# A change to a kernel

A Trainium2 kernel in Tile for eight cores. Each change is traced through the code before it is run; then its result is given, and at the end why.

## The inputs

From the reference program:

~~~python
D_MODEL = 1024
BATCH = 1
SEQ = 1024
DEPTH = 1
CHUNK = 64
PLE_DIM = 256
EPS = 1e-6
LRU_WIDTH = D_MODEL // 2
LRU_BLOCKS = 8
LRU_BLOCK = LRU_WIDTH // LRU_BLOCKS
CONV_WIDTH = 4
LRU_C = 8.0
N_Q_HEADS = 8
N_KV_HEADS = 2
HEAD_DIM = 64
Q_GROUP = N_Q_HEADS // N_KV_HEADS
WINDOW = 128
WINDOW_CHUNKS = WINDOW // CHUNK
ATTN_WIDTH = N_Q_HEADS * HEAD_DIM
KV_WIDTH = N_KV_HEADS * HEAD_DIM
MIX_WIDTH = LRU_WIDTH + ATTN_WIDTH
IN_WIDTH = 2 * LRU_WIDTH + ATTN_WIDTH + 2 * KV_WIDTH
D_FF = 4 * D_MODEL
NEG_INF = -1e30
kernel_name = "hymba_rglru_swa_sink_alibi_block"
_drawn_inputs = setup_float32
def setup_float32(seed: int = 0) -> dict:
    key = jax.random.key(0)
    ks = jax.random.split(key, 24)
    f32 = jnp.float32
    def nrm(k, shape, scale):
        return jax.random.normal(k, shape, f32) * scale
    def gain(k, shape):
        return 1.0 + 0.05 * jax.random.normal(k, shape, f32)
    a0 = jax.random.uniform(ks[10], (DEPTH, LRU_WIDTH), f32, 0.9, 0.999)
    base = a0 ** (1.0 / LRU_C)
    lam = jnp.log(base) - jnp.log1p(-base)
    return {
        "x": nrm(ks[0], (BATCH, SEQ, D_MODEL), 1.0),
        "p": nrm(ks[1], (DEPTH, BATCH, SEQ, PLE_DIM), 1.0),
        "g_mix": gain(ks[2], (DEPTH, D_MODEL)),
        "w_in": nrm(ks[3], (DEPTH, D_MODEL, IN_WIDTH), D_MODEL ** -0.5),
        "w_conv": nrm(ks[4], (DEPTH, CONV_WIDTH, LRU_WIDTH), CONV_WIDTH ** -0.5),
        "b_conv": nrm(ks[5], (DEPTH, LRU_WIDTH), 0.02),
        "w_lru_a": nrm(ks[6], (DEPTH, LRU_BLOCKS, LRU_BLOCK, LRU_BLOCK), LRU_BLOCK ** -0.5),
        "b_lru_a": nrm(ks[7], (DEPTH, LRU_WIDTH), 0.02),
        "w_lru_i": nrm(ks[8], (DEPTH, LRU_BLOCKS, LRU_BLOCK, LRU_BLOCK), LRU_BLOCK ** -0.5),
        "b_lru_i": nrm(ks[9], (DEPTH, LRU_WIDTH), 0.02),
        "lru_lambda": lam,
        "sinks": nrm(ks[11], (DEPTH, N_Q_HEADS), 0.5),
        "g_lru_out": gain(ks[12], (DEPTH, LRU_WIDTH)),
        "g_attn_out": gain(ks[13], (DEPTH, ATTN_WIDTH)),
        "w_out": nrm(ks[14], (DEPTH, MIX_WIDTH, D_MODEL), MIX_WIDTH ** -0.5),
        "g_ffn": gain(ks[15], (DEPTH, D_MODEL)),
        "w_ff1": nrm(ks[16], (DEPTH, D_MODEL, D_FF), D_MODEL ** -0.5),
        "w_ff2": nrm(ks[17], (DEPTH, D_FF, D_MODEL), D_FF ** -0.5),
        "g_ple": gain(ks[18], (DEPTH, D_MODEL)),
        "w_ple_gate": nrm(ks[19], (DEPTH, D_MODEL, D_MODEL), D_MODEL ** -0.5),
        "w_ple_proj": nrm(ks[20], (DEPTH, PLE_DIM, D_MODEL), PLE_DIM ** -0.5),
        "g_final": gain(ks[21], (D_MODEL,)),
    }
def setup_float32(seed=0):
    import zlib
    import numpy as np
    out = dict(_drawn_inputs(seed))
    spreads = {}
    factors = {'b_lru_a': 21.369, 'b_lru_i': 8.0, 'g_ple': 25.929}
    for name, (base, spread) in spreads.items():
        noise = np.random.default_rng([zlib.crc32(name.encode()), seed]).standard_normal(out[name].shape)
        drawn = base * np.exp(spread * noise) if base else spread * noise
        out[name] = __import__('jax').numpy.asarray(drawn.astype(out[name].dtype))
    for name, factor in factors.items():
        out[name] = (out[name] * factor).astype(out[name].dtype)
    return out
def setup_inputs():
    return {k: jnp.asarray(v).astype(jnp.bfloat16) for k, v in setup_float32(0).items()}
~~~

## The kernel

This version passes the check below.

~~~python
import numpy as np
import ml_dtypes
import concourse.bass as bass
from concourse import mybir
from concourse.libnrt import PhysicalAddress, get_dma_mask_from_physical, logical_to_physical_core_id
from concourse.masks import make_identity
F32 = mybir.dt.float32
BF = mybir.dt.bfloat16
ALU = mybir.AluOpType
ACT = mybir.ActivationFunctionType
AX = mybir.AxisListType
POOL = mybir.EngineType.Pool
GROUPS = [list(range(8))]
EPS = 1e-6
def input_shard_spec():
    return {
        "p": (None, None, ("core_a", "core_b", "hbm"), None),
        "w_ff1": (None, None, "hbm"),
        "w_ff2": (None, "hbm", None),
    }
def _bias_table():
    q = np.arange(64)[:, None]
    k = np.arange(128)[None, :]
    dist = np.abs(64 + q - k).astype(np.float32)
    slopes = 2.0 ** (-np.arange(1, 9, dtype=np.float32))
    b = -slopes[:, None, None] * dist[None]
    tab = np.zeros((8, 2, 64, 8, 128), np.float32)
    b = b.reshape(4, 2, 64, 128).transpose(1, 0, 2, 3).reshape(8, 64, 128)
    tab[:] = b.transpose(1, 0, 2)[None, None]
    tab[0, 0, :, :, :64] = -1e30
    return tab.reshape(8, 128, 1024).astype(ml_dtypes.bfloat16)
def _rank_table():
    t = np.zeros((8, 128, 16), np.float32)
    for r in range(8):
        t[r, :, 0] = 0.0 if r == 0 else 1.0
        if r:
            t[r, :, 1 + r - 1] = 1.0
    return t
def kernel(tc, ins, outs):
    nc = tc.nc
    out = outs[0]
    V, S, G, T = nc.vector, nc.scalar, nc.gpsimd, nc.tensor
    bias_d = nc.inline_tensor(_bias_table(), name="bias_tab")
    rank_d = nc.inline_tensor(_rank_table(), name="rank_tab")
    pid = nc.partition_id()
    HAND = {mybir.EngineType.PE, mybir.EngineType.Activation, mybir.EngineType.DVE}
    with tc.sbuf_pool(name="sb", bufs=1) as sb, tc.psum_pool(name="ps", bufs=8) as ps, \
            tc.sbuf_pool(name="rlp", bufs=2) as rlp, tc.manual_schedule(engines=HAND):
        def st(name, shape, dt=F32, tag=None):
            return sb.tile(shape, dt, name=name, tag=tag or name)
        def bank(name, dt=F32):
            n = 512 if dt == F32 else 1024
            return ps.tile([128, n], dt, name=name, tag="bank")
        def bc(v, n, m):
            return v.unsqueeze(2).to_broadcast([128, n, m])
        def v2(ap):
            return ap.rearrange("p (c t) -> p c t", c=2)
        def v4(ap):
            return ap.rearrange("p (c t) -> p c t", c=4)
        cg = st("cg", [64, 128])
        hxr = st("hxr", [128, 8, 128], BF)
        pxr = st("pxr", [128, 8, 128], BF)
        ev = [st("ev%d" % i, [128, 7, 256], BF) for i in range(4)]
        x_in = ins["x"][0]
        xo = st("xo", [128, 1024], BF)
        xh = st("xh", [64, 1024], BF)
        nc.sync.dma_start(out=xo[:], in_=x_in[bass.ds(pid * 128, 128), :])
        nc.sync.dma_start(out=xh[:], in_=x_in[bass.ds((pid + 7) % 8 * 128 + 64, 64), :])
        C = {}
        def consts(tile, eng, names):
            row = 0
            for nm, n in names:
                if nm == "w_conv":
                    s_ = ins[nm][0].rearrange("t (c p) -> (t c) p", p=128)
                else:
                    s_ = ins[nm][0].rearrange("(k p) -> k p", p=128)
                eng.dma_start(out=tile[row:row + n, :], in_=s_)
                C[nm] = (tile, row, n)
                row += n
            return row
        cA = st("cA", [32, 128], BF)
        nA = consts(cA, S, (("g_mix", 8), ("w_conv", 16), ("b_conv", 4)))
        cB = st("cB", [16, 128], BF)
        cC = st("cC", [24, 128], BF)
        ones = st("ones", [128, 128], BF)
        V.memset(ones[:], 1.0)
        identf = st("identf", [128, 128])
        identb = st("identb", [128, 128], BF)
        identz = st("identz", [128, 512], BF)
        make_identity(nc, identf[:])
        G.tensor_copy(identb[:], identf[:])
        G.tensor_copy(identz[:, 0:128], identf[:])
        nB = consts(cB, G, (("lru_lambda", 4),))
        brow = st("brow", [1, 2, 512], BF)
        G.dma_start(out=brow[:, 0, :], in_=ins["b_lru_a"][0:1, :])
        G.dma_start(out=brow[:, 1, :], in_=ins["b_lru_i"][0:1, :])
        S.activation(ev[3][:].rearrange("p r f -> p (r f)").rearrange("p (a f) -> p a f", f=128), ones[:].unsqueeze(1).to_broadcast([128, 14, 128]), ACT.Copy, scale=0.0)
        wga = st("wga", [128, 4, 64], BF)
        wgi = st("wgi", [128, 4, 64], BF)
        S.dma_start(out=wga[:], in_=ins["w_lru_a"][0].rearrange("(c h) i o -> (h i) c o", h=2))
        sink = st("sink", [128, 8], BF)
        biast = st("biast", [128, 1024], BF)
        rk = st("rk", [128, 16])
        w_in_d = ins["w_in"][0].rearrange("(k p) n -> p k n", p=128)
        w_lx = st("w_lx", [128, 8, 512], BF)
        w_q = st("w_q", [128, 8, 512], BF)
        w_kv = st("w_kv", [128, 8, 256], BF)
        w_lg = st("w_lg", [128, 8, 512], BF)
        nc.sync.dma_start(out=w_lx[:], in_=w_in_d[:, :, 0:512])
        nc.sync.dma_start(out=rk[:], in_=rank_d[bass.ds(pid, 1), :, :].rearrange("o p f -> (o p) f"))
        nc.sync.dma_start(out=wgi[:], in_=ins["w_lru_i"][0].rearrange("(c h) i o -> (h i) c o", h=2))
        nc.sync.dma_start(out=w_kv[:], in_=w_in_d[:, :, 1536:1792])
        nc.sync.dma_start(out=w_lg[:], in_=w_in_d[:, :, 512:1024])
        nc.sync.dma_start(out=w_q[:], in_=w_in_d[:, :, 1024:1536])
        nc.sync.dma_start(out=biast[:], in_=bias_d[bass.ds(pid, 1), :, :].rearrange("o p f -> (o p) f"))
        nc.sync.dma_start(out=sink[:], in_=ins["sinks"][0:1, :].to_broadcast([128, 8]))
        nC = consts(cC, nc.sync, (("g_lru_out", 4), ("g_attn_out", 4), ("g_ffn", 8), ("g_ple", 8)))
        p_in = st("p_in", [128, 256], BF)
        w_pp = st("w_pp", [128, 2, 1024], BF)
        nc.sync.dma_start(out=p_in[:], in_=ins["p"][0, 0])
        nc.sync.dma_start(out=w_pp[:], in_=ins["w_ple_proj"][0].rearrange("(k p) n -> p k n", p=128))
        wo_a = st("wo_a", [128, 4, 1024], BF)
        wo_l = st("wo_l", [128, 4, 1024], BF)
        wo_d = ins["w_out"][0].rearrange("(k p) n -> p k n", p=128)
        w1 = [st("w1_%d" % i, [128, 8, 512], BF) for i in range(4)]
        w1_d = ins["w_ff1"][0].rearrange("(k p) n -> p k n", p=128)
        mhalf = st("mhalf", [128, 1])
        V.memset(mhalf[:], -0.5)
        V.memset(identz[:, 128:512], 0.0)
        bda = st("bda", [128, 4, 128], BF)
        bdi = st("bdi", [128, 4, 128], BF)
        V.memset(bda[:], 0.0)
        V.memset(bdi[:], 0.0)
        onz = st("onz", [1, 512], BF)
        V.memset(onz[:, 128:512], 0.0)
        V.memset(onz[:, 0:128], 1.0)
        onesf = st("onesf", [128, 128])
        V.memset(onesf[:], 1.0)
        zer = st("zer", [128, 128])
        V.memset(zer[:], 0.0)
        for i in range(2):
            V.memset(ev[i][:], 0.0)
        G.memset(ev[2][:], 0.0)
        wrm = bank("wrm")
        def warm(n, rhs):
            for _ in range(n):
                T.matmul(wrm[:, 0:rhs.shape[-1]], identb[:], rhs, start=True, stop=True)
        warm(9, identz[:])
        junk = st("junk", [128, 1024], BF)
        junk2 = st("junk2", [128, 512], BF)
        ss0 = st("ss0", [128, 2])
        ssh = st("ssh", [64, 2])
        r0 = st("r0", [128, 1])
        rh = st("rh", [64, 1])
        hT = st("hT", [128, 8, 192], BF)
        xn = st("xn", [128, 1024], BF)
        xnh = st("xnh", [64, 1024], BF)
        CC = {}
        def cv(nm):
            t_, a, n = C[nm]
            return CC[id(t_)][:, a:a + n]
        def rnorm(xt, np_, ss, r_):
            S.activation(junk[0:np_, 0:512], xt[:, 0:512], ACT.Square, accum_out=ss[:, 0:1])
            V.scalar_tensor_tensor(junk2[0:np_, :], xt[:, 512:1024], 1.0, xt[:, 512:1024], ALU.mult, ALU.mult, accum_out=ss[:, 1:2])
            V.tensor_scalar(r_[:], ss[:, 0:1], ss[:, 1:2], 1024 * EPS, ALU.add, ALU.add)
            G.tensor_tensor(r_[:], r_[:], mhalf[0:np_, :], ALU.pow)
        rnorm(xo, 128, ss0, r0)
        rnorm(xh, 64, ssh, rh)
        V.tensor_scalar(xn[:], xo[:], r0[:], 32.0, ALU.mult, ALU.mult)
        cps = bank("cps", BF)
        T.transpose(cps[:, 0:nA], cA[0:nA, :], identb[0:nA, 0:nA])
        T.transpose(cps[:, 32:32 + nB], cB[0:nB, :], identb[0:nB, 0:nB])
        ccA = st("ccA", [128, 32])
        ccB = st("ccB", [128, 16])
        CC[id(cA)] = ccA
        CC[id(cB)] = ccB
        t0 = [bank("t0a", BF), bank("t0b", BF)]
        for k in range(8):
            T.transpose(t0[k // 4][:, 128 * (k % 4):128 * (k % 4) + 128], xn[:, 128 * k:128 * k + 128], identb[:])
        V.tensor_copy(ccA[:, 0:nA], cps[:, 0:nA])
        V.tensor_copy(ccB[:, 0:nB], cps[:, 32:32 + nB])
        V.tensor_scalar(xnh[:], xh[:], rh[:], 32.0, ALU.mult, ALU.mult)
        t1 = bank("t1", BF)
        for k in range(8):
            T.transpose(t1[:, 64 * k:64 * k + 64], xnh[:, 128 * k:128 * k + 128], identb[0:64, 0:64])
        gab = [bank("gab%d" % i) for i in range(2)]
        H = [slice(0, 2), slice(2, 4)]
        def gate(hh, w, c):
            return gab[hh][:, 256 * w + 128 * c:256 * w + 128 * c + 128]
        for hh in range(2):
            for w in range(2):
                for c in range(2):
                    c4 = 2 * hh + c
                    if w == 0 and c == 0:
                        T.matmul(gab[hh][:], brow[0:1, w, 128 * c4:128 * c4 + 128], onz[:], start=True, stop=False, skip_group_check=True)
                    else:
                        T.matmul(gate(hh, w, c), brow[0:1, w, 128 * c4:128 * c4 + 128], ones[0:1, :], start=False, stop=False, skip_group_check=True)
        warm(1, identz[:])
        gm = cv("g_mix")
        lam = cv("lru_lambda")
        la0 = st("la0", [128, 4])
        la1 = st("la1", [128, 4])
        la2 = st("la2", [128, 4])
        la3 = st("la3", [128, 4])
        c8h = st("c8h", [128, 4])
        dmy = st("dmy", [128, 1])
        epsb = st("epsb", [128, 1])
        diag = st("diag", [128, 16, 128], BF)
        def mkdiag(c, eng):
            for t in range(4):
                eng.tensor_scalar(diag[:, 4 * t + c, :], identb[:], cv("w_conv")[:, 4 * t + c:4 * t + c + 1], None, ALU.mult)
        mkdiag(2, G)
        mkdiag(3, G)
        V.tensor_tensor(hT[:, 0:4, 64:192], v4(t0[0][:, 0:512]), bc(gm[:, 0:4], 4, 128), ALU.mult)
        for k in range(4, 8):
            S.activation(hT[:, k, 64:192], t0[1][:, 128 * (k - 4):128 * (k - 4) + 128], ACT.Copy, scale=gm[:, k:k + 1])
        V.tensor_scalar(la0[:], lam, -1.0, None, ALU.mult)
        V.tensor_tensor(la0[:], la0[:], lam, ALU.min)
        V.tensor_tensor(hT[:, :, 0:64], t1[:, 0:512].rearrange("p (k t) -> p k t", k=8), bc(gm, 8, 64), ALU.mult)
        S.activation(la1[:], la0[:], ACT.Exp)
        S.activation(la3[:], la1[:], ACT.Ln, bias=onesf[:, 0:1])
        S.activation(dmy[:], onesf[:, 0:1], ACT.Tanh)
        m4 = st("m4", [128, 4])
        V.tensor_scalar(m4[:], lam, 0.0, 4.0, ALU.min, ALU.mult)
        mkdiag(0, V)
        V.tensor_scalar(la2[:], la1[:], 1.0, None, ALU.add)
        dgs = [(diag[:, 4 * t + 1, :], cv("w_conv")[:, 4 * t + 1:4 * t + 2]) for t in range(4)]
        V.tensor_scalar(dgs[0][0], identb[:], dgs[0][1], None, ALU.mult)
        V.tensor_scalar(la2[:], la2[:], -1.0, 1e-30, ALU.add, ALU.add)
        V.tensor_scalar(dgs[1][0], identb[:], dgs[1][1], None, ALU.mult)
        V.reciprocal(la2[:], la2[:])
        V.tensor_scalar(dgs[2][0], identb[:], dgs[2][1], None, ALU.mult)
        V.tensor_tensor(la2[:], la2[:], la1[:], ALU.mult)
        V.tensor_scalar(dgs[3][0], identb[:], dgs[3][1], None, ALU.mult)
        with tc.collective(replica_groups=GROUPS, shared_outs=[cg[:], hxr[:], pxr[:]] + [e[:] for e in ev], sems=7) as cc:
            s_cg, s_hx, s_px, s_o0, s_o1, s_o2, s_o3 = cc.sems
            s_out = [s_o0, s_o1, s_o2, s_o3]
            lxb = st("lxb", [128, 4, 131], BF)
            lxp = [bank("lxp0"), bank("lxp1")]
            for hh in range(2):
                for c in range(2):
                    for k in range(8):
                        T.matmul(lxp[hh][:, 131 * c:131 * c + 131], w_lx[:, k, 128 * (2 * hh + c):128 * (2 * hh + c) + 128], hT[:, k, 61:192], start=(k == 0), stop=(k == 7))
            def lx_out(hh):
                V.tensor_copy(lxb[:, H[hh], :], v2(lxp[hh][:, 0:262]))
                V.tensor_scalar(lxb[:, H[hh], 0:3], lxb[:, H[hh], 0:3], rk[:, 0:1], None, ALU.mult)
            kvb = bank("kvb")
            def vproj(c):
                for k in range(8):
                    T.matmul(kvb[:, 192 + 128 * c:320 + 128 * c], hT[:, k, 64 * c:64 * c + 128], w_kv[:, k, 128:256], start=(k == 0), stop=(k == 7))
            cvb = [bank("cvb0"), bank("cvb1")]
            lxc = st("lxc", [128, 4, 128], BF)
            def conv(hh):
                for c in range(2):
                    for t in range(4):
                        T.matmul(cvb[hh][:, 128 * c:128 * c + 128], diag[:, 4 * t + 2 * hh + c, :], lxb[:, 2 * hh + c, t:t + 128], start=(t == 0), stop=(t == 3))
            def conv_out(hh):
                V.tensor_tensor(lxc[:, H[hh], :], v2(cvb[hh][:, 0:256]), bc(cv("b_conv")[:, H[hh]], 2, 128), ALU.add)
            def mkbd(bd, wg):
                for h in range(2):
                    V.tensor_copy(bd[64 * h:64 * h + 64, :, 64 * h:64 * h + 64], wg[64 * h:64 * h + 64])
            lx_out(0)
            V.scalar_tensor_tensor(la3[:], la3[:], 1e-30, la2[:], ALU.add, ALU.mult)
            mkbd(bda, wga)
            conv(0)
            vproj(0)
            lx_out(1)
            conv(1)
            V.scalar_tensor_tensor(c8h[:], la3[:], -4.0, m4[:], ALU.mult, ALU.add)
            conv_out(0)
            mkbd(bdi, wgi)
            conv_out(1)
            qT = st("qT", [128, 4, 128], BF)
            for hh in range(2):
                for w, bd in enumerate((bda, bdi)):
                    for c in range(2):
                        T.matmul(gate(hh, w, c), bd[:, 2 * hh + c, :], lxc[:, 2 * hh + c, :], start=False, stop=True, skip_group_check=True)
            lgb = bank("lgb")
            for c in range(4):
                for k in range(8):
                    T.matmul(lgb[:, 128 * c:128 * c + 128], w_lg[:, k, 128 * c:128 * c + 128], hT[:, k, 64:192], start=(k == 0), stop=(k == 7))
            for k in range(8):
                T.matmul(kvb[:, 0:192], w_kv[:, k, 0:128], hT[:, k, :], start=(k == 0), stop=(k == 7))
            vproj(1)
            ta = st("ta", [128, 4, 128])
            ti = st("ti", [128, 4, 128])
            la = st("la", [128, 4, 128])
            aa = st("aa", [128, 4, 128])
            th = st("th", [128, 4, 128])
            q2 = st("q2", [128, 4, 128])
            w_a = st("w_a", [128, 4, 128])
            bt = st("bt", [128, 4, 128])
            hl = st("hl", [128, 4, 128])
            ac = st("ac", [128, 4, 128])
            ab = st("ab", [128, 2, 4])
            kT = st("kT", [128, 192], BF)
            kTs = st("kTs", [128, 192], BF)
            vv = st("vv", [128, 2, 128], BF)
            for hh in range(2):
                S.activation(ta[:, H[hh], :], v2(gab[hh][:, 0:256]), ACT.Tanh, scale=0.5)
                V.scalar_tensor_tensor(la[:, H[hh], :], ta[:, H[hh], :], 1.0, bc(c8h[:, H[hh]], 2, 128), ALU.add, ALU.mult)
                S.activation(ti[:, H[hh], :], v2(gab[hh][:, 256:512]), ACT.Tanh, scale=0.5)
                G.tensor_tensor(bt[:, H[hh], :], ti[:, H[hh], :], lxc[:, H[hh], :], ALU.mult)
                G.tensor_tensor(bt[:, H[hh], :], bt[:, H[hh], :], lxc[:, H[hh], :], ALU.add)
            qb = bank("qb")
            ksb = bank("ksb")
            def qproj(j):
                for k in range(8):
                    T.matmul(qb[:, 128 * j:128 * j + 128], w_q[:, k, 128 * j:128 + 128 * j], hT[:, k, 64:192], start=(k == 0), stop=(k == 7))
            for hh in range(2):
                S.activation(aa[:, H[hh], :], la[:, H[hh], :], ACT.Exp)
                S.activation(th[:, H[hh], :], la[:, H[hh], :], ACT.Tanh, scale=-1.0)
                V.tensor_tensor(q2[:, H[hh], :], aa[:, H[hh], :], aa[:, H[hh], :], ALU.mult)
            for hh in range(2):
                V.scalar_tensor_tensor(w_a[:, H[hh], :], q2[:, H[hh], :], 1.0, th[:, H[hh], :], ALU.add, ALU.mult)
            V.tensor_copy(kT[:], kvb[:, 0:192])
            qproj(0)
            qproj(1)
            for g in range(2):
                T.matmul(ksb[64 * g:64 * g + 64, 0:192], identb[:, 64 - 64 * g:128 - 64 * g], kT[:], start=True, stop=True, skip_group_check=True)
            qproj(2)
            qproj(3)
            ptp = bank("ptp", BF)
            pT2 = st("pT2", [128, 2, 128], BF)
            for k in range(2):
                T.transpose(ptp[:, 128 * k:128 * k + 128], p_in[:, 128 * k:128 * k + 128], identb[:])
            for c in range(2):
                V.tensor_tensor_scan(ac[:, c, :], aa[:, c, :], zer[:], 1.0, ALU.mult, ALU.add)
            for hh in range(2):
                S.activation(w_a[:, H[hh], :], w_a[:, H[hh], :], ACT.Sqrt, scale=0.25)
            lgh = st("lgh", [128, 512], tag="ta")
            u = st("u", [128, 512], tag="th")
            S.activation(u[:], lgb[:], ACT.Square, scale=0.21145921592589)
            S.activation(lgh[:], lgb[:], ACT.Copy, scale=0.5)
            G.tensor_tensor(u[:], u[:], lgh[:], ALU.mult)
            G.tensor_tensor(u[:], u[:], lgh[:], ALU.add)
            S.activation(kTs[:], ksb[:, 0:192], ACT.Copy)
            S.activation(vv[:], v2(kvb[:, 192:448]), ACT.Copy)
            S.activation(qT[:], v4(qb[:]), ACT.Copy, scale=0.125)
            S.activation(pT2[:], v2(ptp[:, 0:256]), ACT.Copy)
            S.activation(dmy[:], onesf[:, 0:1], ACT.Tanh)
            sk = [bank("sc0"), bank("sc1")]
            def scores(g):
                T.matmul(sk[g][:], identb[:], biast[:, 512 * g:512 * g + 512], start=True, stop=False, skip_group_check=True)
                for j in range(4):
                    kk = kT if j // 2 == g else kTs
                    for c in range(2):
                        T.matmul(sk[g][64 * c:64 * c + 64, 128 * j:128 * j + 128], qT[64 * g:64 * g + 64, j, 64 * c:64 * c + 64],
                                 kk[64 * g:64 * g + 64, 64 * c:64 * c + 128], start=False, stop=True, skip_group_check=True)
            for hh in range(2):
                V.tensor_tensor(bt[:, H[hh], :], bt[:, H[hh], :], w_a[:, H[hh], :], ALU.mult)
            for c in range(4):
                V.tensor_tensor_scan(hl[:, c, :], aa[:, c, :], bt[:, c, :], 0.0, ALU.mult, ALU.add)
            for c in range(2, 4):
                V.tensor_tensor_scan(ac[:, c, :], aa[:, c, :], zer[:], 1.0, ALU.mult, ALU.add)
            V.tensor_copy(ab[:, 1, :], hl[:, :, 127])
            V.tensor_scalar(ab[:, 0, :], ac[:, :, 127], rk[:, 0:1], None, ALU.mult)
            S.activation(u[:], u[:], ACT.Tanh, scale=1.5957691216057308)
            scores(0)
            abp = bank("abp")
            T.transpose(abp[0:8, 0:128], ab[:].rearrange("p a c -> p (a c)"), identf[:])
            scores(1)
            mx = st("mx", [128, 8])
            den = st("den", [128, 8])
            skf = st("skf", [128, 8])
            pr = st("pr", [128, 8, 128])
            prn = st("prn", [128, 8, 128], BF)
            sinkr = sink[:].rearrange("p (j r) -> p r j", r=2)
            GS = [slice(0, 4), slice(4, 8)]
            def rowmax(g):
                V.tensor_tensor(mx[:, GS[g]], mx[:, GS[g]], sinkr[:, g, :], ALU.max)
                V.tensor_tensor(skf[:, GS[g]], sinkr[:, g, :], mx[:, GS[g]], ALU.subtract)
                V.tensor_scalar(mx[:, GS[g]], mx[:, GS[g]], -1.0, None, ALU.mult)
            abT = st("abT", [8, 128])
            V.tensor_reduce(mx[:, GS[0]], v4(sk[0][:]), AX.X, ALU.max)
            V.tensor_copy(abT[:], abp[0:8, 0:128])
            rowmax(0)
            inc = cc.remote_dma_broadcast_einops(cg[:], abT[:], remote_sem=s_cg, repeat="R p f -> S (R p) f")
            cc.wait_inc(s_cg, inc, acquire=[cg[:]])
            for t_, d_ in [(wo_l, wo_d[:, 0:4, :]), (wo_a, wo_d[:, 4:8, :])] + [(w1[i], w1_d[:, :, 512 * i:512 * i + 512]) for i in range(2)]:
                G.tensor_copy(t_[0:1, 0, 0:1], abT[0:1, 0:1])
                nc.sync.dma_start(out=t_[:], in_=d_)
            t_g = st("t_g", [128, 512], tag="q2")
            G.tensor_tensor(t_g[:], u[:], lgh[:], ALU.mult)
            G.tensor_tensor(t_g[:], t_g[:], lgh[:], ALU.add)
            cgp = bank("cgp")
            T.matmul(cgp[:, 0:64], cg[:], identf[0:64, 0:64].rearrange("p (r x) -> p x r", r=8), start=True, stop=True)
            cps3 = bank("cps3", BF)
            T.transpose(cps3[:, 0:nC], cC[0:nC, :], identb[0:nC, 0:nC])
            ccC = st("ccC", [128, 24])
            CC[id(cC)] = ccC
            pp = st("pp", [128, 1024], BF)
            ch = st("ch", [128, 32])
            cb = st("cb", [128, 4, 8])
            ca = st("ca", [128, 32])
            hin = st("hin", [128, 4])
            hc = st("hc", [128, 4, 128], tag="w_a")
            yl = st("yl", [128, 4, 128], BF)
            sql = st("sql", [128, 4, 128], BF)
            def exps(g):
                for h in range(4 * g, 4 * g + 4):
                    S.activation(pr[:, h, :], sk[g][:, 128 * (h % 4):128 * (h % 4) + 128], ACT.Exp, bias=mx[:, h:h + 1], accum_out=den[:, h:h + 1])
                    if h == 4 * g:
                        S.activation(skf[:, GS[g]], skf[:, GS[g]], ACT.Exp)
            def hcar(c):
                V.scalar_tensor_tensor(hc[:, c, :], ac[:, c, :], hin[:, c:c + 1], hl[:, c, :], ALU.mult, ALU.add)
            m1, s1, n1 = mx[:, GS[1]], skf[:, GS[1]], sinkr[:, 1, :]
            V.tensor_reduce(m1, v4(sk[1][:]), AX.X, ALU.max)
            V.tensor_copy(ca[:], cgp[:, 0:32])
            V.tensor_tensor(m1, m1, n1, ALU.max)
            V.tensor_tensor_scan(ch[:], ca[:], cgp[:, 32:64], 0.0, ALU.mult, ALU.add)
            V.tensor_tensor(s1, n1, m1, ALU.subtract)
            V.tensor_tensor(cb[:], ch[:].rearrange("p (c r) -> p c r", c=4), rk[:, 1:9].unsqueeze(1).to_broadcast([128, 4, 8]), ALU.mult)
            V.tensor_scalar(m1, m1, -1.0, None, ALU.mult)
            V.tensor_reduce(hin[:], cb[:], AX.X, ALU.add)
            exps(0)
            exps(1)
            V.tensor_tensor(den[:, GS[0]], den[:, GS[0]], skf[:, GS[0]], ALU.add)
            hcar(0)
            V.reciprocal(den[:, GS[0]], den[:, GS[0]])
            for c in range(1, 4):
                hcar(c)
            V.tensor_tensor(yl[:], hc[:], v4(t_g[:]), ALU.mult)
            S.activation(sql[:], yl[:], ACT.Square)
            V.tensor_tensor(den[:, GS[1]], den[:, GS[1]], skf[:, GS[1]], ALU.add)
            V.tensor_tensor(prn[:, GS[0], :], pr[:, GS[0], :], bc(den[:, GS[0]], 4, 128), ALU.mult)
            V.tensor_copy(ccC[:, 0:nC], cps3[:, 0:nC])
            V.reciprocal(den[:, GS[1]], den[:, GS[1]])
            ptb = [bank("ptb0", BF), bank("ptb1", BF)]
            pT = st("pT", [128, 8, 128], BF)
            ob = bank("ob")
            ob3 = v4(ob[:])
            def ptrans(g):
                for h in range(4 * g, 4 * g + 4):
                    T.transpose(ptb[g][:, 128 * (h % 4):128 * (h % 4) + 128], prn[:, h, :], identb[:])
                S.activation(pT[:, GS[g], :], v4(ptb[g][:, 0:512]), ACT.Copy)
            def pv(g):
                for c in range(2):
                    for kv in range(2):
                        T.matmul(ob3[64 * g:64 * g + 64, 2 * kv:2 * kv + 2, 64 * c:64 * c + 64], vv[:, c, 64 * kv:64 * kv + 64],
                                 pT[:, 4 * g + 2 * kv:4 * g + 2 * kv + 2, 64 * c:64 * c + 64], start=True, stop=True, skip_group_check=True)
            x1p = [None] * 4
            def x1c(m):
                return x1p[m // 2][:, 128 * (m % 2):128 * (m % 2) + 128]
            nrm = {}
            nbs = bank("nbs")
            x1p[:] = [bank("x1p%d" % i) for i in range(4)]
            nbe = bank("nbe")
            def ms_sum(col, sq):
                for j in range(4):
                    T.matmul(nbs[:, col:col + 1], sq[:, j, :], ones[:, 0:1], start=(j == 0), stop=(j == 3))
                c_ = st("msc%d" % col, [128, 1])
                V.tensor_scalar(c_[:], nbs[:, col:col + 1], 1.0 / 512, EPS, ALU.mult, ALU.add)
                G.tensor_tensor(c_[:], c_[:], mhalf[:], ALU.pow)
                nrm[col] = c_
            def ms_bc(col):
                dg = st("msd%d" % col, [128, 128], tag="dg")
                V.tensor_scalar(dg[:], identf[:], nrm[col][:], None, ALU.mult)
                T.matmul(nbe[:, 128 * col:128 * col + 128], onesf[:], dg[:], start=True, stop=True)
                return nbe[:, 128 * col:128 * col + 128].unsqueeze(1).to_broadcast([128, 2, 128])
            for i in range(4):
                T.matmul(x1p[i][:, 0:256], xo[:, 256 * i:256 * i + 128], identz[:, 0:256], start=True, stop=False, skip_group_check=True)
            for m in range(1, 8, 2):
                T.matmul(x1c(m), xo[:, 128 * m:128 * m + 128], identb[:], start=False, stop=False, skip_group_check=True)
            for _ in range(4):
                T.matmul(nbe[:], identb[:], identz[:], start=True, stop=True)
            ms_sum(0, sql)
            ylg = st("ylg", [128, 4, 128], BF)
            G.tensor_tensor(ylg[:], yl[:], bc(cv("g_lru_out"), 4, 128), ALU.mult)
            V.tensor_tensor(prn[:, GS[1], :], pr[:, GS[1], :], bc(den[:, GS[1]], 4, 128), ALU.mult)
            ptrans(0)
            ptrans(1)
            s_l = ms_bc(0)
            pv(0)
            yln = st("yln", [128, 4, 128], BF)
            for hh in range(2):
                V.tensor_tensor(yln[:, H[hh], :], ylg[:, H[hh], :], s_l, ALU.mult)
            pv(1)
            sqa = st("sqa", [128, 4, 128], BF)
            yag = st("yag", [128, 4, 128], BF)
            yan = st("yan", [128, 4, 128], BF, tag="sql")
            S.activation(sqa[:], ob3, ACT.Square)
            def wol(k):
                for m in range(8):
                    T.matmul(x1c(m), wo_l[:, k, 128 * m:128 * m + 128], yln[:, k, :], start=False, stop=False, skip_group_check=True)
            wol(0)
            ms_sum(1, sqa)
            V.tensor_tensor(yag[:], ob3, bc(cv("g_attn_out"), 4, 128), ALU.mult)
            wol(1)
            wol(2)
            s_a = ms_bc(1)
            wol(3)
            ppb = [bank("ppb0"), bank("ppb1")]
            for hf in range(2):
                for k in range(2):
                    T.matmul(ppb[hf][:], pT2[:, k, :], w_pp[:, k, 512 * hf:512 * hf + 512], start=(k == 0), stop=(k == 1))
                S.activation(pp[:, 512 * hf:512 * hf + 512], ppb[hf][:], ACT.Copy, scale=0.5)
            for hh in range(2):
                V.tensor_tensor(yan[:, H[hh], :], yag[:, H[hh], :], s_a, ALU.mult)
            for k in range(4):
                for m in range(8):
                    T.matmul(x1c(m), wo_a[:, k, 128 * m:128 * m + 128], yan[:, k, :], start=False, stop=(k == 3), skip_group_check=True)
            w2 = [st("w2_%d" % i, [128, 16, 256], BF, tag=(None, None, "wo_l", "wo_a")[i]) for i in range(4)]
            w2_d = ins["w_ff2"][0].rearrange("(m p) n -> p m n", p=128)
            w_g = [st("w_g%d" % i, [128, 4, 1024], BF, tag=("w_lx", "w_lg")[i]) for i in range(2)]
            wg_d = ins["w_ple_gate"][0].rearrange("(k p) n -> p k n", p=128)
            h2 = st("h2", [128, 8, 128], BF)
            sq1 = st("sq1", [128, 8, 128], BF, tag="prn")
            x1T = st("x1T", [128, 8, 128])
            gf = cv("g_ffn")
            for i in range(4):
                if i % 2 == 0:
                    V.tensor_tensor(h2[:, 2 * i:2 * i + 2, :], v2(x1p[i][:, 0:256]), bc(gf[:, 2 * i:2 * i + 2], 2, 128), ALU.mult)
                else:
                    for m in range(2 * i, 2 * i + 2):
                        S.activation(h2[:, m, :], x1c(m), ACT.Copy, scale=gf[:, m:m + 1])
            def pair_send(dst, src, sem):
                for arm in tc.SwitchCoreId([POOL], n=128):
                    pa_ = PhysicalAddress.from_phys(arm.pa.phys ^ 1)
                    m = get_dma_mask_from_physical(arm.pa.phys, arm.pa.phys ^ 1)
                    cc.remote_dma(dst, src, remote_sem=sem, pid=pa_.pnc, routing_id=pa_.rid, dma_engine_mask=m)
                cc.wait_inc(sem, 16, acquire=[dst])
            pair_send(hxr[:], h2[:], s_hx)
            gfin = st("gfin", [128, 1024], BF)
            gfin_d = ins["g_final"].rearrange("(o n) -> o n", o=1)
            def late(t, dst, src, after=None):
                G.tensor_copy(t, h2[0:1, 7, 0:1] if after is None else after)
                nc.sync.dma_start(out=dst, in_=src)
            for i in range(2, 4):
                late(w1[i][0:1, 0, 0:1], w1[i][:], w1_d[:, :, 512 * i:512 * i + 512])
            for i in range(4):
                late(w2[i][0:1, 0, 0:1], w2[i][:], w2_d[:, :, 256 * i:256 * i + 256])
            late(w_g[0][0:1, 0, 0:1], w_g[0][:], wg_d[:, 0:4, :])
            for i in (1, 3, 0, 2):
                S.activation(sq1[:, 2 * i:2 * i + 2, :], v2(x1p[i][:, 0:256]), ACT.Square)
            for i in (0, 2, 1, 3):
                V.tensor_copy(x1T[:, 2 * i:2 * i + 2, :], v2(x1p[i][:, 0:256]))
            af = st("af", [128, 2, 16, 128], BF, tag="w_q")
            r2 = st("r2", [128, 128])
            def bc4(ap):
                return ap.unsqueeze(1).to_broadcast([128, 4, 128])
            def ff1(src, who, ms):
                for m4 in ms:
                    b = bank("f1")
                    for mm in range(4):
                        for k in range(8):
                            T.matmul(b[:, 128 * mm:128 * mm + 128], w1[m4][:, k, 128 * mm:128 * mm + 128], src[:, k, :], start=(k == 0), stop=(k == 7))
                    if who == 0 and m4 == 0:
                        rb = bank("rb")
                        for m in range(8):
                            T.matmul(rb[:, 0:128], ones[:], sq1[:, m, :], start=(m == 0), stop=(m == 7))
                        V.tensor_scalar(r2[:], rb[:, 0:128], 1.0 / 1024, EPS, ALU.mult, ALU.add)
                        V.reciprocal(r2[:], r2[:])
                    rl = rlp.tile([128, 4, 128], BF, name="rl")
                    S.activation(rl[:], v4(b[:]), ACT.Relu)
                    dst = af[:, who, 4 * m4:4 * m4 + 4, :]
                    if who:
                        V.tensor_tensor(dst, rl[:], rl[:], ALU.mult)
                    else:
                        rq = rlp.tile([128, 4, 128], F32, name="rq")
                        V.tensor_tensor(rq[:], rl[:], rl[:], ALU.mult)
                        V.tensor_tensor(dst, rq[:], bc4(r2[:]), ALU.mult)
            ff1(h2, 0, (0, 1))
            ff1(hxr, 1, (0, 1, 2, 3))
            ff1(h2, 0, (2, 3))
            def ff2c(dst, m, who):
                for k in range(16):
                    T.matmul(dst, w2[m // 2][:, k, 128 * (m % 2):128 * (m % 2) + 128], af[:, who, k, :], start=(k == 0), stop=(k == 15))
            px = st("px", [128, 8, 128], BF, tag="q2")
            for hf in range(2):
                b = bank("fp")
                for mm in range(4):
                    ff2c(b[:, 128 * mm:128 * mm + 128], 4 * hf + mm, 1)
                S.activation(px[:, 4 * hf:4 * hf + 4, :], v4(b[:]), ACT.Copy)
            pair_send(pxr[:], px[:], s_px)
            late(w_g[1][0:1, 0, 0:1], w_g[1][:], wg_d[:, 4:8, :], px[0:1, 7, 0:1])
            late(gfin[0:1, 0:1], gfin[:], gfin_d.to_broadcast([128, 1024]), px[0:1, 7, 0:1])
            S.activation(dmy[:], r2[:, 0:1], ACT.Tanh)
            base = st("base", [128, 8, 128], tag="pr")
            for hf in range(2):
                sl = slice(4 * hf, 4 * hf + 4)
                V.tensor_tensor(base[:, sl, :], pxr[:, sl, :], bc4(r2[:]), ALU.mult)
                V.tensor_tensor(base[:, sl, :], base[:, sl, :], x1T[:, sl, :], ALU.add)
            x2b = st("x2b", [128, 8, 128], BF, tag="la")
            h3 = st("h3", [128, 8, 128], BF, tag="bt")
            sq3 = st("sq3", [128, 8, 128], BF, tag="aa")
            gp = cv("g_ple")
            gt = st("gt", [128, 1024], BF, tag="diag")
            x3 = st("x3", [128, 1024], BF, tag="x1T")
            u2 = st("u2", [128, 1024], BF, tag="w_pp")
            r3 = st("r3", [128, 1])
            t3 = [bank("t3a", BF), bank("t3b", BF)]
            b3 = bank("s3b")
            def post(m):
                T.matmul(b3[:, 0:1], sq3[:, m, :], ones[:, 0:1], start=(m == 0), stop=(m == 7))
                T.transpose(t3[m // 4][:, 128 * (m % 4):128 * (m % 4) + 128], x2b[:, m, :], identb[:])
            for m in range(8):
                b = bank("fo_")
                ff2c(b[:, 0:128], m, 0)
                V.tensor_tensor(x2b[:, m, :], b[:, 0:128], base[:, m, :], ALU.add)
                V.tensor_scalar(h3[:, m, :], x2b[:, m, :], gp[:, m:m + 1], None, ALU.mult)
                S.activation(sq3[:, m, :], x2b[:, m, :], ACT.Square)
                for j in ((), (), (), (), (0,), (1, 2), (3,), (4, 5))[m]:
                    post(j)
                if m == 6:
                    V.tensor_tensor(u2[:, 0:512], t3[0][:, 0:512], pp[:, 0:512], ALU.add)
            CS = [slice(0, 320), slice(320, 640), slice(640, 896), slice(896, 1024)]
            gbk = []
            for qq in range(4):
                b = bank("gb")
                n = CS[qq].stop - CS[qq].start
                for k in range(8):
                    if qq == 0 and k == 7:
                        post(6)
                        post(7)
                        V.tensor_scalar(r3[:], b3[:, 0:1], 1024 * EPS, 1.0 / 256, ALU.add, ALU.mult)
                        G.tensor_tensor(r3[:], r3[:], mhalf[:], ALU.pow)
                        V.tensor_tensor(u2[:, 512:1024], t3[1][:, 0:512], pp[:, 512:1024], ALU.add)
                    T.matmul(b[:, 0:n], h3[:, k, :], w_g[k // 4][:, k % 4, CS[qq]], start=(k == 0), stop=(k == 7))
                gbk.append(b[:, 0:n])
            fo = st("fo", [128, 1024], BF, tag="xn")
            x3g = st("x3g", [128, 1024], BF, tag="hl")
            s4 = st("s4", [128, 4])
            r4 = st("r4", [128, 1])
            r4p = st("r4p", [128, 1])
            def tanh_(qq):
                S.activation(gt[:, CS[qq]], gbk[qq], ACT.Tanh, scale=r3[:])
            def mix(qq):
                sl = CS[qq]
                V.tensor_tensor(gt[:, sl], gt[:, sl], pp[:, sl], ALU.mult)
                V.tensor_tensor(x3[:, sl], gt[:, sl], u2[:, sl], ALU.add)
            def ssq(qq, eng):
                if eng is S:
                    S.activation(junk[:, CS[qq]], x3[:, CS[qq]], ACT.Square, accum_out=s4[:, qq:qq + 1])
                else:
                    V.scalar_tensor_tensor(junk2[:, CS[qq].start - 512:CS[qq].stop - 512], x3[:, CS[qq]], 1.0, x3[:, CS[qq]], ALU.mult, ALU.mult, accum_out=s4[:, qq:qq + 1])
            def gmul(sl):
                V.tensor_tensor(x3g[:, sl], x3[:, sl], gfin[:, sl], ALU.mult)
            tanh_(0)
            mix(0)
            tanh_(1)
            ssq(0, S)
            gmul(CS[0])
            mix(1)
            tanh_(2)
            gmul(CS[1])
            mix(2)
            tanh_(3)
            ssq(1, S)
            ssq(2, V)
            mix(3)
            gmul(CS[2])
            ssq(3, V)
            V.tensor_scalar(r4p[:], s4[:, 0:1], s4[:, 1:2], 1024 * EPS, ALU.add, ALU.add)
            V.tensor_tensor(r4p[:], r4p[:], s4[:, 2:3], ALU.add)
            V.tensor_scalar(r4[:], s4[:, 3:4], r4p[:], 1.0 / 1024, ALU.add, ALU.mult)
            G.tensor_tensor(r4[:], r4[:], mhalf[:], ALU.pow)
            gmul(CS[3])
            def fin(eng, i):
                sl = slice(256 * i, 256 * i + 256)
                if eng is S:
                    S.activation(fo[:, sl], x3g[:, sl], ACT.Copy, scale=r4[:])
                else:
                    V.tensor_scalar(fo[:, sl], x3g[:, sl], r4[:], None, ALU.mult)
            fin(S, 0)
            fin(V, 2)
            fin(V, 1)
            fin(V, 3)
            out3 = out[0].rearrange("(r p) n -> p r n", p=128)
            order = (2, 0, 1, 3)
            for arm in tc.SwitchCoreId([POOL], n=256):
                lg = arm.logical % 8
                root = logical_to_physical_core_id(arm.logical - lg, arm.node_id_4 if hasattr(arm, "node_id_4") else 0, trn_type="TRN2")
                for qq in order:
                    if lg:
                        to = PhysicalAddress.from_phys(root)
                        m = get_dma_mask_from_physical(arm.pa.phys, root)
                        eng = [e for e in range(16) if m >> e & 1][:8]
                        m = sum(1 << e for e in eng)
                        cc.remote_dma(ev[qq][:, lg - 1, :], fo[:, 256 * qq:256 * qq + 256], remote_sem=s_out[qq], pid=to.pnc, routing_id=to.rid, dma_engine_mask=m)
                    else:
                        cc.wait_inc(s_out[qq], 56, acquire=[ev[qq][:]])
            nc.sync.dma_start(out=out3[:, 0, :], in_=fo[:])
            for qq in order:
                nc.sync.dma_start(out=out3[:, 1:8, 256 * qq:256 * qq + 256], in_=ev[qq][:])
~~~

## The check

Each version is built for the chip and then run in the instruction-level simulator with its race detector on. The run must end, and the outputs must be finite and agree with the reference within bounds. A version can fail by a data race, a semaphore race, a deadlock, NaN or inf, wrong values, a read of memory that it has not written, or a refusal by the build. The simulator fills memory that was never written with NaN and refuses most reads of bytes that still belong to an earlier tile. Tile gives a tile its slot at its first write; tiles of one tag take their slots in the order in which the code first writes them, while other ready work may be reordered; a deadlock over slots is found when the kernel is built.

## Change 1, to the kernel above

~~~diff
--- before.py
+++ after.py
@@ -181,6 +181,7 @@
         V.tensor_copy(ccB[:, 0:nB], cps[:, 32:32 + nB])
         V.tensor_scalar(xnh[:], xh[:], rh[:], 32.0, ALU.mult, ALU.mult)
         t1 = bank("t1", BF)
+        warm(1, identz[:, 0:384])
         for k in range(8):
             T.transpose(t1[:, 64 * k:64 * k + 64], xnh[:, 128 * k:128 * k + 128], identb[0:64, 0:64])
         gab = [bank("gab%d" % i) for i in range(2)]
@@ -195,7 +196,6 @@
                         T.matmul(gab[hh][:], brow[0:1, w, 128 * c4:128 * c4 + 128], onz[:], start=True, stop=False, skip_group_check=True)
                     else:
                         T.matmul(gate(hh, w, c), brow[0:1, w, 128 * c4:128 * c4 + 128], ones[0:1, :], start=False, stop=False, skip_group_check=True)
-        warm(1, identz[:])
         gm = cv("g_mix")
         lam = cv("lru_lambda")
         la0 = st("la0", [128, 4])
@@ -281,7 +281,6 @@
                     T.matmul(lgb[:, 128 * c:128 * c + 128], w_lg[:, k, 128 * c:128 * c + 128], hT[:, k, 64:192], start=(k == 0), stop=(k == 7))
             for k in range(8):
                 T.matmul(kvb[:, 0:192], w_kv[:, k, 0:128], hT[:, k, :], start=(k == 0), stop=(k == 7))
-            vproj(1)
             ta = st("ta", [128, 4, 128])
             ti = st("ti", [128, 4, 128])
             la = st("la", [128, 4, 128])
@@ -313,6 +312,7 @@
                 V.tensor_tensor(q2[:, H[hh], :], aa[:, H[hh], :], aa[:, H[hh], :], ALU.mult)
             for hh in range(2):
                 V.scalar_tensor_tensor(w_a[:, H[hh], :], q2[:, H[hh], :], 1.0, th[:, H[hh], :], ALU.add, ALU.mult)
+            V.tensor_tensor_scan(ac[:, 0, :], aa[:, 0, :], zer[:], 1.0, ALU.mult, ALU.add)
             V.tensor_copy(kT[:], kvb[:, 0:192])
             qproj(0)
             qproj(1)
@@ -324,7 +324,7 @@
             pT2 = st("pT2", [128, 2, 128], BF)
             for k in range(2):
                 T.transpose(ptp[:, 128 * k:128 * k + 128], p_in[:, 128 * k:128 * k + 128], identb[:])
-            for c in range(2):
+            for c in range(1, 2):
                 V.tensor_tensor_scan(ac[:, c, :], aa[:, c, :], zer[:], 1.0, ALU.mult, ALU.add)
             for hh in range(2):
                 S.activation(w_a[:, H[hh], :], w_a[:, H[hh], :], ACT.Sqrt, scale=0.25)
@@ -335,10 +335,9 @@
             G.tensor_tensor(u[:], u[:], lgh[:], ALU.mult)
             G.tensor_tensor(u[:], u[:], lgh[:], ALU.add)
             S.activation(kTs[:], ksb[:, 0:192], ACT.Copy)
-            S.activation(vv[:], v2(kvb[:, 192:448]), ACT.Copy)
             S.activation(qT[:], v4(qb[:]), ACT.Copy, scale=0.125)
-            S.activation(pT2[:], v2(ptp[:, 0:256]), ACT.Copy)
             S.activation(dmy[:], onesf[:, 0:1], ACT.Tanh)
+            vproj(1)
             sk = [bank("sc0"), bank("sc1")]
             def scores(g):
                 T.matmul(sk[g][:], identb[:], biast[:, 512 * g:512 * g + 512], start=True, stop=False, skip_group_check=True)
@@ -356,6 +355,7 @@
             V.tensor_copy(ab[:, 1, :], hl[:, :, 127])
             V.tensor_scalar(ab[:, 0, :], ac[:, :, 127], rk[:, 0:1], None, ALU.mult)
             S.activation(u[:], u[:], ACT.Tanh, scale=1.5957691216057308)
+            S.activation(pT2[:], v2(ptp[:, 0:256]), ACT.Copy)
             scores(0)
             abp = bank("abp")
             T.transpose(abp[0:8, 0:128], ab[:].rearrange("p a c -> p (a c)"), identf[:])
@@ -390,6 +390,7 @@
             ccC = st("ccC", [128, 24])
             CC[id(cC)] = ccC
             pp = st("pp", [128, 1024], BF)
+            ppb = [bank("ppb0"), bank("ppb1")]
             ch = st("ch", [128, 32])
             cb = st("cb", [128, 4, 8])
             ca = st("ca", [128, 32])
@@ -413,8 +414,10 @@
             V.tensor_tensor(cb[:], ch[:].rearrange("p (c r) -> p c r", c=4), rk[:, 1:9].unsqueeze(1).to_broadcast([128, 4, 8]), ALU.mult)
             V.tensor_scalar(m1, m1, -1.0, None, ALU.mult)
             V.tensor_reduce(hin[:], cb[:], AX.X, ALU.add)
+            V.tensor_copy(ccC[:, 0:nC], cps3[:, 0:nC])
             exps(0)
             exps(1)
+            S.activation(pp[:, 0:512], ppb[0][:], ACT.Copy, scale=0.5)
             V.tensor_tensor(den[:, GS[0]], den[:, GS[0]], skf[:, GS[0]], ALU.add)
             hcar(0)
             V.reciprocal(den[:, GS[0]], den[:, GS[0]])
@@ -422,9 +425,10 @@
                 hcar(c)
             V.tensor_tensor(yl[:], hc[:], v4(t_g[:]), ALU.mult)
             S.activation(sql[:], yl[:], ACT.Square)
+            S.activation(pp[:, 512:1024], ppb[1][:], ACT.Copy, scale=0.5)
+            S.activation(vv[:], v2(kvb[:, 192:448]), ACT.Copy)
             V.tensor_tensor(den[:, GS[1]], den[:, GS[1]], skf[:, GS[1]], ALU.add)
             V.tensor_tensor(prn[:, GS[0], :], pr[:, GS[0], :], bc(den[:, GS[0]], 4, 128), ALU.mult)
-            V.tensor_copy(ccC[:, 0:nC], cps3[:, 0:nC])
             V.reciprocal(den[:, GS[1]], den[:, GS[1]])
             ptb = [bank("ptb0", BF), bank("ptb1", BF)]
             pT = st("pT", [128, 8, 128], BF)
@@ -458,17 +462,29 @@
                 V.tensor_scalar(dg[:], identf[:], nrm[col][:], None, ALU.mult)
                 T.matmul(nbe[:, 128 * col:128 * col + 128], onesf[:], dg[:], start=True, stop=True)
                 return nbe[:, 128 * col:128 * col + 128].unsqueeze(1).to_broadcast([128, 2, 128])
-            for i in range(4):
+            def x1fill(i):
                 T.matmul(x1p[i][:, 0:256], xo[:, 256 * i:256 * i + 128], identz[:, 0:256], start=True, stop=False, skip_group_check=True)
-            for m in range(1, 8, 2):
+                m = 2 * i + 1
                 T.matmul(x1c(m), xo[:, 128 * m:128 * m + 128], identb[:], start=False, stop=False, skip_group_check=True)
+            x1fill(0)
+            x1fill(1)
+            for hf in range(2):
+                for k in range(2):
+                    T.matmul(ppb[hf][:], pT2[:, k, :], w_pp[:, k, 512 * hf:512 * hf + 512], start=(k == 0), stop=(k == 1))
             for _ in range(4):
                 T.matmul(nbe[:], identb[:], identz[:], start=True, stop=True)
             ms_sum(0, sql)
+            V.tensor_tensor(prn[:, GS[1], :], pr[:, GS[1], :], bc(den[:, GS[1]], 4, 128), ALU.mult)
             ylg = st("ylg", [128, 4, 128], BF)
-            G.tensor_tensor(ylg[:], yl[:], bc(cv("g_lru_out"), 4, 128), ALU.mult)
-            V.tensor_tensor(prn[:, GS[1], :], pr[:, GS[1], :], bc(den[:, GS[1]], 4, 128), ALU.mult)
+            def ylgc(c):
+                S.activation(ylg[:, c, :], yl[:, c, :], ACT.Copy, scale=cv("g_lru_out")[:, c:c + 1])
+            ylgc(0)
+            ylgc(1)
             ptrans(0)
+            x1fill(2)
+            x1fill(3)
+            ylgc(2)
+            ylgc(3)
             ptrans(1)
             s_l = ms_bc(0)
             pv(0)
@@ -488,13 +504,8 @@
             V.tensor_tensor(yag[:], ob3, bc(cv("g_attn_out"), 4, 128), ALU.mult)
             wol(1)
             wol(2)
+            wol(3)
             s_a = ms_bc(1)
-            wol(3)
-            ppb = [bank("ppb0"), bank("ppb1")]
-            for hf in range(2):
-                for k in range(2):
-                    T.matmul(ppb[hf][:], pT2[:, k, :], w_pp[:, k, 512 * hf:512 * hf + 512], start=(k == 0), stop=(k == 1))
-                S.activation(pp[:, 512 * hf:512 * hf + 512], ppb[hf][:], ACT.Copy, scale=0.5)
             for hh in range(2):
                 V.tensor_tensor(yan[:, H[hh], :], yag[:, H[hh], :], s_a, ALU.mult)
             for k in range(4):
~~~

### Trace

1. Hunks in order.
 - `warm(1, identz[:, 0:384])` goes before the `t1` transposes, and `warm(1, identz[:])` after the gate bias matmuls goes: bank `wrm`.
 - `vproj(1)` moves from after the K projection to after the dummy `Tanh`: bank `kvb`, columns 320:448.
 - The `ac` scan for c=0 moves ahead of the `kT` copy, leaving `range(1, 2)`.
 - The `vv` copy leaves its place, and the `pT2` copy moves behind the `u` tanh.
 - `ppb` is created beside `pp`.
 - The `ccC` copy moves before `exps(0)`; `pp[:, 0:512]` is evacuated after `exps(1)`; `pp[:, 512:1024]` and `vv` after `sql`.
 - The `x1p` fills become `x1fill(i)`, and the `ppb` matmuls sit between `x1fill(1)` and the `nbe` matmuls.
 - `ylg` moves from GpSimd to four ScalarE activations; `prn` group 1 moves up a few lines.
 - `wol(3)` precedes `ms_bc(1)`, and the old `ppb` block goes.

2. The warm matmul writes `wrm[:, 0:384]` with `start=True, stop=True`. Nothing reads `wrm`. `identz` is complete: columns 0:128 by `G.tensor_copy`, 128:512 by the memset to 0.0, both before it in code. 384 fp32 columns are 1536 bytes, inside a 2 KiB bank. Closed.

3. Does a late `vproj(1)` harm `kvb`? Its k=0 matmul has start set, which clears the written-bits of the whole bank but leaves the data (the Trainium skill's page on PSUM). The column ranges 0:192 and 192:320 are finished groups by then, so no open sum loses its bits. Columns 320:448 see k=0 overwrite, k=1..6 add, k=7 stop. The sole reader of 192:448 is the `vv` copy, now after `sql`, later than both `vproj` calls. `pv(0)` reads `vv` later still. The VectorE `kT` read and this PE write share a bank, and Tile orders same-bank pairs within one tensor. Values are intact.

4. Scans: c=0 runs once, then c=1 from `range(1, 2)`, and c=2,3 from the unchanged loop. Each `ac[:, c, :]` is written once, with `aa` written earlier by the Exp loop. The `ab` read of `ac[:, :, 127]` follows all four. Closed.

5. `pT2`: `ptp` is written by two transposes, read after the `u` tanh, and `pT2` is consumed by the later matmuls. The write under that name precedes its read. Closed.

6. `ccC`: `cps3` is transposed before the new copy position. `cv("g_lru_out")` takes columns 0:4 of `ccC`, first read by `ylgc(0)`, far later. In `ylgc`, c=0..3 takes `yl[:, c, :]` as [128,128] and a [128,1] fp32 scale; an ACTIVATE accepts a per-partition scale. All four parts are written before `yln` reads them. Legal and complete.

7. Now `ppb`, whose declaration moved and whose read and write were split. The lines in code order are:
 `ppb = [bank("ppb0"), bank("ppb1")]`
 `S.activation(pp[:, 0:512], ppb[0][:], ACT.Copy, scale=0.5)`
 `S.activation(pp[:, 512:1024], ppb[1][:], ACT.Copy, scale=0.5)`
 then, past `x1fill(0)` and `x1fill(1)`, `T.matmul(ppb[hf][:], pT2[:, k, :], ...)`.
 Question: does anything write `ppb[0]` before the first activation? `bank` only makes a tile handle, and a tile gets its slot at its first write. Searching between the declaration and the activation: the code writes `ca`, `ch`, `cb`, `hin`, `ccC`, `pr` and `skf`, and none is `ppb`. The only writers are the four matmuls with hf=0,1 and k=0,1.

8. Could the order on the machine still put the matmuls first? PE, Activation and DVE are in `HAND`, and `tc.manual_schedule(engines=HAND)` keeps their written orders per engine. Across engines, Tile tracks read-after-write and write-after-read by access history as instructions are traced. At the trace of the activation `ppb[0]` has no writer, so no edge from a matmul to it can exist. When the matmul is traced, the earlier read is the recorded access, so the edge runs from the activation to the matmul: the write waits for the read. The data flow is reversed, on both halves. No explicit wait, manual dependency or semaphore in these lines points the other way.

9. What does the activation read? The tile `ppb0` has no data. If an address is bound, its bank is one of eight rotating slots, holding bytes of an earlier tile such as `ksb` or `lgb`, or another tile's live bytes. Either way it is bytes not written under this name; the simulator refuses such reads. Were it let through, `pp` would hold foreign values and flow into `u2` and `mix`, but the read comes first.

10. Slots beyond that: in code order the first writes are x1p0, x1p1, ppb0, ppb1, nbe, nbs, ptb0, x1p2, x1p3, ptb1, ob. Six banks (four `x1p`, nbe, nbs) persist. `kvb` is released by the `vv` copy, and `sc0`/`sc1` by `exps`, both ahead of those PE lines' needs. `ob` needs a bank back from `ppb` or `ptb0`, whose last accesses precede it. No cycle appears there on its own.

11. `x1fill(i)`: for i=0 the start matmul covers columns 0:256, with the zero half of `identz` giving 0 in 128:256, then m=1 adds at 128:256. i=3 does m=7 likewise. The four cover m=1,3,5,7 before `wol(0)`. `wol(3)` before `ms_bc(1)` only changes issue order: `wol` reads `yln`, and `ms_bc` writes `nbe` columns 128:256.

12. Weighing: steps 2 to 6, 10 and 11 close. Steps 7 to 9 hold on every schedule: both `pp` evacuations come before any write of `ppb0` and `ppb1`. The forecast is a read of memory never written under its tile; a refusal or a stall while the build binds the slot is the lesser alternative.

Verdict before the run: it reads memory that it has not written, or goes out of bounds (chance of passing: 3 in 100).

### Result

The version read memory that it had not written, or went out of bounds.

~~~text
concourse.bass_interp.WorkerFailure: Worker process crashed during simulation: 1 (exit code 1), 2 (exit code 1), 3 (exit code 1), 4 (exit code 1), 5 (exit code 1), 6 (exit code 1), 7 (exit code 1), 8 (exit code 1)
Worker 1 raised RuntimeError: Attempt to read data for psum tensor ppb0_587 (id: 22) accessed memory that's potentially conflicting with
- wrm_194 (line 53, id: 1)
- cvb0_340 (line 53, id: 11)
- ptp_499 (line 53, 
~~~

## Why change 1 failed

Another version passed the same check. Against the failing version:

~~~diff
--- before.py
+++ after.py
@@ -391,6 +391,9 @@
             CC[id(cC)] = ccC
             pp = st("pp", [128, 1024], BF)
             ppb = [bank("ppb0"), bank("ppb1")]
+            for hf in range(2):
+                for k in range(2):
+                    T.matmul(ppb[hf][:], pT2[:, k, :], w_pp[:, k, 512 * hf:512 * hf + 512], start=(k == 0), stop=(k == 1))
             ch = st("ch", [128, 32])
             cb = st("cb", [128, 4, 8])
             ca = st("ca", [128, 32])
@@ -468,9 +471,6 @@
                 T.matmul(x1c(m), xo[:, 128 * m:128 * m + 128], identb[:], start=False, stop=False, skip_group_check=True)
             x1fill(0)
             x1fill(1)
-            for hf in range(2):
-                for k in range(2):
-                    T.matmul(ppb[hf][:], pT2[:, k, :], w_pp[:, k, 512 * hf:512 * hf + 512], start=(k == 0), stop=(k == 1))
             for _ in range(4):
                 T.matmul(nbe[:], identb[:], identz[:], start=True, stop=True)
             ms_sum(0, sql)
~~~

The change splits an adjacent pair. In the first passing kernel each `S.activation(pp[:, 512 * hf:512 * hf + 512], ppb[hf][:], ...)` followed its two `T.matmul(ppb[hf][:], pT2[:, k, :], ...)` in one loop, which protected it. The changed code evacuates `pp[:, 0:512]` after `exps(1)` and `pp[:, 512:1024]` after `sql`, while the four matmuls, the only writers of `ppb`, come after `x1fill(1)`, later in code.

`bank` only names a tile; the slot comes with the first write. Tile derives dependencies from traced accesses, so when the first evacuation is traced no writer exists to wait for. The matmul can only be ordered behind that read. The simulator therefore meets a read of `ppb0` whose bank still carries earlier tiles; the printed part of the message names `wrm`, `cvb0` and `ptp` as potentially conflicting. The deciding rule, a read needs an earlier write under that name, comes from the check's text and the message.

The repair's first hunk issues the four matmuls directly after the declaration, and the second removes the late ones. `pT2` is already written there, so this cures the order.

A chip would give wrong values too (not run): the Trainium skill's PSUM page says nothing resets PSUM data within a process, so `pp` would take foreign values, and `u2` and `mix` carry them to the output.

The trace in hindsight. The forecast was right. Steps 7 to 9 decided it: no writer of `ppb0` before the evacuation, and a dependency running from read to write.

Step 7 is incomplete in its list: "the code writes `ca`, `ch`, `cb`, `hin`, `ccC`, `pr` and `skf`". Between declaration and first evacuation `mx` (through `m1`) and `den` (`accum_out` in `exps`) are written too. Neither is `ppb`, so the finding stands.

Step 10 names only `ob` as needing a bank back. By its own order `x1p3` is the ninth tile for eight banks, so `x1p3` and `ptb1` need one back before `ob` does; the last accesses of `ppb0`, `ppb1` and `ptb0` still come early enough in code, and the result does not turn on it.

Step 8 rests on a reading of `tc.manual_schedule`, whose body is not printed; the missing earlier writer decides without it.

The result settles step 12's alternative: the build did produce a program, and the refusal came in simulation. No second fault was named.

To carry over. When a change hoists a PSUM evacuation away from the matmuls that fill its tile, find the first write under that tile name in code order; Tile cannot make a read wait for a write that is traced later.
